# A change to a kernel

A Trainium2 kernel in raw Bass. Each change is traced through the code before it is run; then its result is given, and at the end why.

## The inputs

From the reference program:

~~~python
D_MODEL = 1024
BATCH = 1
SEQ = 256
DEPTH = 2
CHUNK = 64
Q_BLOCK = 128
N_A_LAYERS = DEPTH // 2
N_B_LAYERS = DEPTH - N_A_LAYERS
EPS = 1e-6
NEG = -1e30
A_HEADS = 16
A_HEAD_DIM = D_MODEL // A_HEADS
IDX_HEADS = 8
IDX_DIM = 64
TOPK_MAX = 256
A_IN_COLS = A_HEADS * A_HEAD_DIM + 2 * A_HEAD_DIM + IDX_HEADS * IDX_DIM + IDX_DIM + IDX_HEADS
N_BUCKETS = 32
MAX_DISTANCE = 128
B_HEADS = 16
QK_NOPE = 64
QK_ROPE = 32
QK_DIM = QK_NOPE + QK_ROPE
V_DIM = 64
KV_LORA = 256
Q_LORA = 384
ROPE_THETA = 10000.0
D_FF = 4 * D_MODEL
DEPTH_2 = 1
MLSTM_HEADS = 4
MLSTM_HEAD_DIM = D_MODEL // MLSTM_HEADS
MLSTM_WIDTH = MLSTM_HEADS * MLSTM_HEAD_DIM
MLSTM_CONV = 4
MLSTM_CHUNK = 128
ATTN_GROUPS = ((128, 1), (512, 4), (2048, 16))
ATTN_HEADS_PER_GROUP = 8
ATTN_HEAD_DIM = 64
ATTN_N_GROUPS = len(ATTN_GROUPS)
ATTN_HEADS = ATTN_N_GROUPS * ATTN_HEADS_PER_GROUP
ATTN_WIDTH = ATTN_HEADS * ATTN_HEAD_DIM
ATTN_OUT = ATTN_HEADS_PER_GROUP * ATTN_HEAD_DIM
ATTN_BLOCK = 128
def setup_inputs(seed=0):
    out = dict(first_inputs(seed))
    for name, value in second_inputs(seed + 1).items():
        if name != "x":
            out[name + "_2"] = value
    return out
def setup_inputs(seed=0):
    import zlib
    import numpy as np
    out = dict(_drawn_inputs(seed))
    spreads = {}
    factors = {'a_q_norm': 8.0,
     'a_k_norm': 8.0,
     'kv_norm': 8.0,
     'kv_lora_norm': 8.0,
     'k_norm': 8.0,
     'b_attn_norm': 8.0,
     'b_q_lora_norm': 8.0,
     'b_q_norm': 8.0,
     'norm_mix_g_2': 8.0,
     'conv_b_2': 200.0,
     'mlstm_norm_g_2': 47.006,
     'norm_ffn_g_2': 6.544,
     'rel_bias_2': 2.9,
     'norm_final_g_2': 20.171}
    for name, (base, spread) in spreads.items():
        noise = np.random.default_rng([zlib.crc32(name.encode()), seed]).standard_normal(out[name].shape)
        drawn = base * np.exp(spread * noise) if base else spread * noise
        out[name] = __import__('jax').numpy.asarray(drawn.astype(out[name].dtype))
    for name, factor in factors.items():
        out[name] = (out[name] * factor).astype(out[name].dtype)
    return out
~~~

## The kernel

This version passes the check below. Parts that the changes do not touch are left out, as marked.

~~~python
from contextlib import ExitStack
import math
import numpy as np
import concourse.bass as bass
from concourse import mybir
F32 = mybir.dt.float32
F32R = mybir.dt.float32r
BF16 = mybir.dt.bfloat16
ALU = mybir.AluOpType
ACT = mybir.ActivationFunctionType
AX = mybir.AxisListType.X
P = 128
SEQ = 256
NB = SEQ // P
D = 1024
KT = D // P
# ... lines 17 to 29 left out
M_HEADS = 4
# ... lines 31 to 81 left out
def program(nc, t):
# ... lines 83 to 87 left out
    with ctx:
# ... lines 89 to 93 left out
        xA = sb("xA", [P, 2, KT, SEQ], F32R)
# ... lines 95 to 99 left out
        ones_sq = sb("ones_sq", [P, P])
# ... lines 101 to 115 left out
        with nc.sbuf_tensor("arena", [P, 20480], F32) as arena:
            pass
        down_split = sb("down_split", [P, 4 * 3584], F32R)
        psum = ctx.enter_context(nc.psum_tensor("psum", [P, 8, 512], F32))
        tab_a = nc.dram_tensor("tab_a", (16, 512), F32, kind="Internal")
        tab_c = nc.dram_tensor("tab_c", (24, 512), F32, kind="Internal")
        skew_a = nc.dram_tensor("skew_a", (16, P, SEQ), F32, kind="Internal")
        skew_c = nc.dram_tensor("skew_c", (24, P, SEQ), F32, kind="Internal")
        def area(at, *dims, rows=P):
            n = int(np.prod(dims))
            v = arena[0:rows, at:at + n]
            if len(dims) == 2:
                v = v.rearrange("p (a b) -> p a b", b=dims[1])
            if len(dims) == 3:
                v = v.rearrange("p (a b c) -> p a b c", b=dims[1], c=dims[2])
            return v
        junk = area(2048, NB, D)
        late_junk = area(18944, 512)
        b_junk = area(18432, 512)
        done = {}
# ... lines 136 to 288 left out
        plan("norm_mean_ready", [f"{n}.ms{b}" for n in norms for b in range(2) if n not in ("A", "M0", "B", "M1")])
        plan("norm_root_ready", [f"{n}.sd{b}" for n in norms for b in range(2) if n not in ("A", "M0", "B", "M1")])
# ... lines 291 to 305 left out
        for n, e in enumerate(hi_events):
# ... lines 307 to 317 left out
        s_tab = sem("tables_stored")
# ... lines 319 to 323 left out
        act_step = sem("act_step")
# ... lines 325 to 328 left out
        plan("a_input_mean_ready", ["A.ms"])
        plan("a_input_root_ready", ["A.sd"])
# ... lines 331 to 333 left out
        plan("a_mean_ready", ["A.k.ms", "A.q.ms0", "A.q.ms1"])
        plan("a_root_ready", ["A.k.sd", "A.q.sd0", "A.q.sd1"])
# ... lines 336 to 354 left out
        plan("query_sums_ready", [f"B.q.ms{j}" for j in (0, 3)])
        plan("query_root_ready", [f"B.q.sd{j}" for j in (0, 3)])
# ... lines 357 to 370 left out
        plan("mlstm_reciprocal", [f"C.rec{h}" for h in range(M_HEADS)])
        plan("mlstm_negated_row", ["C.nm"])
        plan("mlstm_negmean", [f"C.mu{h}" for h in range(M_HEADS)])
# ... lines 374 to 409 left out
        A = {"q": area(0, NB, 1024), "sq": area(2048, NB, 1024), "qT": area(4096, KT, SEQ),
             "qiT": area(6144, 4, SEQ), "kiT": area(7168, SEQ), "kvw": area(7424, NB, 200),
             "kid": area(7824, NB, 128), "kdup": area(8080, NB, 128), "kT": area(8336, SEQ),
             "score": area(8592, NB, SEQ), "P": area(9104, 4, 384), "PT": area(10640, 2, 384),
             "o": area(12304, 4, 512), "toep": area(14352, 16, SEQ)}
        vrows = area(14352, 2, P)
        lrow_a, lrow_c = area(14608, 512, rows=16), area(19472, 512, rows=24)
        one_hot_a, one_hot_c = area(15632, 512, rows=32), area(18448, 512, rows=32)
        off_c = area(18960, 512, rows=24)
        casts = area(19984, 2, P)
        relb = area(20240, 64, rows=32)
        half_buf, sum_buf, sqr_buf = area(4096, 2, 512), area(5120, 512), area(5632, 512)
        B = {"k": area(0, NB, 2048), "q": area(4096, NB, 2048), "v": area(8192, NB, 1024),
             "kT": area(10240, 16, SEQ), "qT": area(14336, 16, SEQ), "ckv": area(18432, NB, 288),
             "R": area(19008, NB, 2 * ROPE), "Ra": area(19136, NB, 2 * ROPE), "Rb": area(19264, NB, 2 * ROPE),
             "lsq": area(19392, 288), "zsq": area(10240, 3, SEQ), "ksq": area(16384, 2 * NB, 512), "qsq": area(19680, NB, 384), "lastsq": area(17408, NB, 384),
             "P": area(4096, 4, 384), "PT": area(6144, 2, 384), "o": area(0, 4, 512)}
        C = {"qa": area(0, 12, SEQ), "ka": area(3072, 12, SEQ), "qk": area(6144, 16, SEQ),
             "vm": area(10240, NB * M_HEADS, 257), "so": area(12296, NB, 1024),
             "hm": area(14344, NB, 1024),
             "acc": area(14344, 2, SEQ), "toep": area(16392, 2, GROUPS * SEQ),
             "gT": area(16392, 2, SEQ, rows=M_HEADS), "g": area(16904, 4, SEQ, rows=M_HEADS),
             "E": area(17928, 2, 384), "ST": area(19080, 2, 384),
             "va": area(6144, NB, 1536), "gate": area(10240, 16, SEQ), "P": area(17928, 2, 1152),
             "PT0": area(14344, 2, 768), "PT1": area(9216, 2, 384), "rd": area(15880, SEQ), "y": area(16136, SEQ),
             "junk": area(19464, SEQ),
             "pa": area(0, KT, SEQ), "m": area(2048, 2, 2 * SEQ)}
        neg_row = area(16904 + 2 * SEQ, SEQ + P, rows=M_HEADS)
        ones4 = area(18184, SEQ, rows=M_HEADS)
        down_hi = [down_split[:, 7168 * j:7168 * j + 3584] for j in range(2)]
        down_lo = [down_split[:, 7168 * j + 3584:7168 * j + 7168] for j in range(2)]
        wsum = area(14336, 4, 512)
        raw_bufs = [raw[0][:, :], raw[1][:, :], down_raw[:, 0:SLOT], area(16384, SLOT),
                    landing[:, 0:SLOT], landing[:, SLOT:2 * SLOT], down_raw[:, 0:SLOT]]
# ... lines 444 to 447 left out
        gate_buf, rs_row = area(18432, 512), area(18944, SEQ)
        fin_g = area(19456, D)
        fin = area(10240, NB, D)
# ... lines 451 to 453 left out
        ss4, sd, rs, ms = st[:, 314:318], st[:, 2:4], st[:, 4:6], st[:, 0:2]
        spare = st[:, 320:321]
        hs, hd, hr = st[:, 8:40], st[:, 40:72], st[:, 72:104]
# ... lines 457 to 500 left out
        def toep_c(eng, h):
            src = skew_c.ap()[h::G_HEADS].rearrange("g p s -> p g s")
# ... lines 503 to 505 left out
        def _(pe):
            def open_bank(name, b):
                if uses[b]:
                    pe.wait_ge(read_sem[b], uses[b])
                uses[b] += 1
                bank[name], full[name], read[name] = b, (full_sem[b], uses[b]), (read_sem[b], uses[b])
                return psum[:, b, :]
# ... lines 513 to 519 left out
            def three(out, lh, ll, rh, rl, start, stop, skip=False):
                nc.tensor.matmul(out, lh, rh, start=start, stop=False, skip_group_check=skip)
                nc.tensor.matmul(out, lh, rl, start=False, stop=False, skip_group_check=skip)
                return nc.tensor.matmul(out, ll, rh, start=False, stop=stop, skip_group_check=skip)
            def feature_major(name, x, b, n=256, kt=KT, ready=None, between=None):
# ... lines 525 to 527 left out
                for nt in range(n // P):
                    bb = b + nt // 2
                    if nt % 2 == 0:
                        out = open_bank(f"{name}.{nt // 2}", bb)
                    for k in range(kt):
                        if ready and nt == 0:
                            ready(k)
                        ins = three(out[:, (nt % 2) * 256:(nt % 2) * 256 + 256],
# ... lines 536 to 542 left out
            def token_major(name, x, b, n=256, kt=KT, ready=None):
# ... lines 544 to 546 left out
                out = open_bank(f"{name}.0", b)
                for blk in range(NB):
                    for k in range(kt):
                        if ready and blk == 0:
                            ready(k)
                        ins = three(out[:, blk * 256:blk * 256 + n],
# ... lines 553 to 556 left out
            def down_products(c, xh, xl, start, stop, closing, skip=False, banks=(0, 1, 2, 3), quarters=(0, 1, 2, 3)):
                hi, lo = slot(c, 2, D)
                for quarter in quarters:
                    blk, half = quarter // 2, quarter % 2
                    for k in range(2):
                        ins = three(psum[:, banks[quarter], :], xh(k, blk), xl(k, blk),
# ... lines 563 to 567 left out
            def open_residual(tag):
                for b in range(4):
                    open_bank(f"{tag}.res{b}", res_banks.get(tag, (0, 1, 2, 3))[b])
            def residual_step(tag, j, x, ready, quarters=(0, 1, 2, 3)):
# ... lines 572 to 575 left out
                ins = down_products(c, lambda k, blk: x[:, 0, 2 * j + k, blk * P:blk * P + P],
                                    lambda k, blk: x[:, 1, 2 * j + k, blk * P:blk * P + P],
                                    j == 0, j == 3, names if j == 3 else None,
                                    banks=res_banks.get(tag, (0, 1, 2, 3)), quarters=quarters)
# ... lines 580 to 597 left out
            def norm_transposes(n):
                outs = {}
# ... lines 600 to 610 left out
            def wait_read(name):
                pe.wait_ge(*read[name])
# ... lines 613 to 647 left out
            def open_seven(n):
                for b in range(4):
                    open_bank(f"{n}.res{b}", b)
                for m in ("M1", "M5", "M6", "M7"):
                    open_bank(f"{n}.{m}", seven[m][0])
            def seven_products(s, p, order, loop=None, start=False, closing=None, part=None):
                def count(at):
                    return along([at(x) for x in loop[0]], loop[1]) if loop else at(p)
                if part in (None, 0):
# ... lines 657 to 661 left out
                for m in order:
                    b, x, w = seven[m]
                    ins = three(psum[:, b, :], xh[:, x, :], xl[:, x, :], wh[:, w, :], wl[:, w, :], start, True, True)
                    if closing and b >= 4:
                        close_bank(ins, f"{closing}.{m}")
                if part in (None, 1):
                    ins.then_inc(seven_done, 1)
            def four_products(s, n):
# ... lines 670 to 674 left out
                for blk in range(NB):
                    for half in range(2):
                        b = 2 * blk + half
                        for k in range(2):
                            cols_ = slice(512 * half, 512 * half + 512)
                            ins = three(psum[:, b, :], xh[:, 2 * k + blk, :], xl[:, 2 * k + blk, :],
                                        wh[:, k, cols_], wl[:, k, cols_], b == 0 and k == 0, k == 1, True)
                        close_bank(ins, f"{n}.res{b}")
            def mlp(i):
# ... lines 684 to 688 left out
                def up_step(c, s_count, lo_count, j2, tiles=None):
# ... lines 690 to 693 left out
                    for nt, k in tiles or ((nt, k) for nt in range(2) for k in range(KT)):
                        out = psum[:, 4 + 2 * j2 + nt, :]
                        nc.tensor.matmul(out, hi[:, k, nt * P:nt * P + P], xA[:, :, k, :], start=k == 0, stop=False)
                        ins = nc.tensor.matmul(out[:, 0:SEQ], lo[:, k, nt * P:nt * P + P], xA[:, 0, k, :],
# ... lines 698 to 711 left out
                for b in range(4):
                    open_bank(names[b], b)
# ... lines 714 to 733 left out
            def attention(L, logits, vcol, tag, between):
# ... lines 735 to 739 left out
                def outputs(h):
                    g, at = h // 4, (h % 4) * 64
                    if h % 4 == 0:
                        open_bank(f"{L}.o{g}", g % 2)
# ... lines 744 to 755 left out
                def product(j, quarters):
                    residual_step(tag, j, xA, lambda j: read[f"{L}.oT{j}"], quarters)
# ... lines 758 to 785 left out
                last_residual_step(tag, "M0" if L == "A" else "M1", xA, lambda j: read[f"{L}.oT{j}"])
            logit_bank = (4, 5, 2, 3)
            pe.wait_ge(*done["ones"])
            for _ in range(8):
                nc.tensor.matmul(psum[:, 7, 0:P], ones_sq[:, :], ones_sq[:, :], start=True, stop=True)
            pe.wait_ge(s_ident, 16)
            pe.wait_ge(s_gain, 16)
            out = open_bank("gain_a", 7)
            ins = nc.tensor.transpose(out[:, 0:KT], scales[0:KT, 0, :], ident[0:KT, 0:KT])
            close_bank(ins, "gain_a")
            for blk in range(NB):
                pe.wait_ge(s_x[blk], 16)
                for j in range(4):
                    if blk == 0:
                        open_bank(f"A.xT{j}", j)
                    for k in (j, j + 4):
                        at = ((k // 4) * 2 + blk) * P
# ... lines 803 to 810 stand in the diff
            out = open_bank("kvwi.0", 4)
            low_ready = norm_tile("A")
            tokens = [(out[:, blk * 256:blk * 256 + 200], slice(blk * P, blk * P + P)) for blk in range(NB)]
            for part in range(2):
                if part:
                    pe.wait_ge(hi_sem, high[c])
                for blk, (o, t_) in enumerate(tokens):
                    for k in range(4 * part, 4 * part + 4):
                        pe.wait_ge(*done[f"A.hi{k}"])
                        nc.tensor.matmul(o, xA[:, 0, k, t_], hi[:, k, :], start=k == blk == 0, stop=False,
                                         skip_group_check=True)
                    for k in range(4 * part, 4 * part + 4):
                        low_ready(k)
                        nc.tensor.matmul(o, xA[:, 1, k, t_], hi[:, k, :], start=False, stop=False, skip_group_check=True)
            weights(c)
            for o, t_ in tokens:
                for k in range(KT):
                    ins = nc.tensor.matmul(o, xA[:, 0, k, t_], lo[:, k, :], start=False, stop=k == KT - 1,
# ... lines 829 to 832 left out
            out = open_bank("tab_a", 6)
            ins = nc.tensor.matmul(out[0:16, :], relb[:, 0:16], one_hot_a, start=True, stop=True)
            close_bank(ins, "tab_a")
            feature_major("qi0", xA, 5)
            pe.wait_ge(*done["A.kid"])
            transposed("A.kiT", 6, [A["kid"][:, blk, :] for blk in range(NB)])
            def dots(heads, banks):
                for h, b in zip(heads, banks):
                    open_bank(f"A.dots{h}", b)
                for two in (heads[0:2], heads[2:4]):
                    for blk, c0, w in ((0, 0, 128), (1, 128, 256)):
                        for h in two:
                            r0 = (h % 2) * 64
                            ins = nc.tensor.matmul(psum[:, bank[f"A.dots{h}"], c0:c0 + w],
                                                   A["qiT"][r0:r0 + 64, h // 2, blk * P:blk * P + P],
                                                   A["kiT"][r0:r0 + 64, 0:w], start=True, stop=True)
                            if blk == NB - 1:
                                close_bank(ins, f"A.dots{h}")
            def first_dots():
                wait_read("qi0.0")
                wait_read("A.kiT")
                dots((0, 1, 2, 3), (2, 3, 6, 7))
            pe.wait_ge(s_vrow_pool, 16 * N_VROW)
            out = open_bank("vecs", 7)
            nc.tensor.transpose(out[:, 0:V_CW], vrows[0:V_CW, 0, :], ident[0:V_CW, 0:V_CW])
# ... lines 858 to 878 stand in the diff
                        chunk_done[c] = full[f"q{j}.1"]
                    else:
                        ins.then_inc(step_sem, 1)
                        steps[0] += 1
                        chunk_done[c] = (step_sem, steps[0])
            def query_transposes(j, banks):
                pe.wait_ge(*done[f"A.qn{j}"])
# ... lines 886 to 895 stand in the diff
            pe.wait_ge(*done["A.mask1"])
            pe.wait_ge(*done["A.ident"])
            def logits_a(i):
                pair = (2 * i, 2 * i + 1)
                for h in pair:
                    open_bank(f"A.h{h}.S", logit_bank[h % 4])
# ... lines 902 to 915 left out
            out = open_bank("tab_c", 1)
            nc.tensor.matmul(out[0:24, :], relb[:, 16:40], one_hot_c, start=True, stop=False)
            ins = nc.tensor.matmul(out[0:24, :], ident[0:24, 0:24], off_c, start=False, stop=True)
            close_bank(ins, "tab_c")
            def between_a(i):
                if i == 1:
                    query_transposes(1, (6, 7))
# ... lines 923 to 929 left out
            outs = [open_bank(f"B.z{nt}", nt) for nt in range(3)]
            for part in range(2):
                c = index[f"dq{'ab'[part]}"]
                hi, lo = slot(c, 4, 384)
                weights(c)
                for k, nt in ([(k, nt) for k in range(4) for nt in range(3)], [(k, nt) for nt in range(3) for k in range(4)])[part]:
                    kk = 4 * part + k
                    if nt == 0:
                        pe.wait_ge(*done[f"B.qlo{kk}"])
                    ins = three(outs[nt][:, 0:SEQ], hi[:, k, nt * P:nt * P + P], lo[:, k, nt * P:nt * P + P],
                                xB[:, 0, kk, :], xB[:, 1, kk, :], kk == 0, kk == KT - 1)
                    if kk == KT - 1:
                        close_bank(ins, f"B.z{nt}")
                if part:
# ... lines 944 to 948 left out
            outs = []
            for part in range(2):
                c = index[f"dkv{'ab'[part]}"]
                hi, lo = slot(c, 4, 288)
                weights(c)
                for blk in range(NB):
                    if part == 0:
                        outs.append(open_bank(f"B.dkv{blk}", (3, 7)[blk]))
                    for k in range(4):
                        kk = 4 * part + k
                        if blk == 0:
                            if kk % 4 < 2:
                                pe.wait_ge(*done[f"B.klo{kk}"])
                            else:
                                wait_read(f"B.xT{2 * (kk // 4) + kk % 2}")
                        ins = three(outs[blk][:, 0:288], xA[:, 0, kk, blk * P:blk * P + P], xA[:, 1, kk, blk * P:blk * P + P],
                                    hi[:, k, :], lo[:, k, :], kk == 0, kk == KT - 1)
                    if part:
                        close_bank(ins, f"B.dkv{blk}")
                if part:
# ... lines 969 to 975 left out
            def queries_b(j, banks, between=None):
# ... lines 977 to 979 left out
                for blk, b in enumerate(banks):
                    out = open_bank(f"uq{j}.{blk}", b)
                    for k in range(3):
                        ins = three(out[:, 0:384], cqT[:, 0, k, blk * P:blk * P + P], cqT[:, 1, k, blk * P:blk * P + P],
# ... lines 984 to 988 left out
            def keys_values(g, banks):
# ... lines 990 to 992 left out
                for i, b in enumerate(banks):
                    blk, half = i // 2, i % 2
                    out = open_bank(f"ukv{g}.{i}", b)
                    for k in range(2):
                        ins = three(out, ckvT[:, 0, k, blk * P:blk * P + P], ckvT[:, 1, k, blk * P:blk * P + P],
# ... lines 998 to 1009 left out
            def keys_turned(us, banks):
                pe.wait_ge(*read[f"ukv{us[0] // 4}.3"])
                pe.wait_ge(*done[f"B.kr{us[0] // 4}"])
                for u, b in zip(us, banks):
                    heads_turned("k", u, b)
            def queries_turned(us, banks):
                for u, b in zip(us, banks):
# ... lines 1017 to 1023 left out
            out = open_bank("B.zz", 2)
            for blk in range(NB):
                for nt in range(3):
                    ins = nc.tensor.matmul(out[:, blk:blk + 1], B["zsq"][:, nt, blk * P:blk * P + P], ones_sq[:, 0:1],
# ... lines 1028 to 1064 left out
            def token_part(name, part, banks, ready=None):
# ... lines 1066 to 1071 left out
                for blk in range(NB):
                    for k in range(4):
                        kk = 4 * part + k
# ... lines 1075 to 1292 left out
        def _(sp):
# ... lines 1294 to 1389 left out
        def _(pool):
# ... lines 1391 to 1394 left out
            def run(ins, then=None):
                if then is None:
                    n_pool[0] += 1
                    then = (pool_step, n_pool[0])
                ins.then_inc(then[0], 1)
                pool.wait_ge(*then)
# ... lines 1401 to 1468 left out
        def _(act):
            n_act = [0]
            def run(out, in_, func, then=None, **kw):
                ins = nc.scalar.activation(out, in_, func, **kw)
                if then is None:
                    n_act[0] += 1
                    then = (act_step, n_act[0])
                ins.then_inc(then[0], 1)
                act.wait_ge(*then)
# ... lines 1478 to 1536 left out
            def final_norm():
                run(spare, ident[:, 0:1], ACT.Sqrt)
                for b in range(NB):
                    for i in (2 * b, 2 * b + 1):
                        act.wait_ge(*read[f"F.res{i}"])
                        run(junk[:, b, (i % 2) * 512:(i % 2) * 512 + 512], hres[:, b, (i % 2) * 512:(i % 2) * 512 + 512],
                            ACT.Square, done[f"Z.ss{b}"] if i % 2 else None, accum_out=ss4[:, i:i + 1])
                    act.wait_ge(*done[f"Z.ms{b}"])
                    run(sd[:, b:b + 1], ss4[:, 2 * b:2 * b + 1], ACT.Sqrt, done[f"Z.sd{b}"],
                        bias=ms[:, b:b + 1], scale=1.0 / D)
# ... lines 1547 to 1549 left out
            def late_norm(n, tag, behind_high=None):
                for k in range(KT):
# ... lines 1552 to 1556 left out
                    nc.scalar.activation(xA[:, 0, k, :], psum[:, late_bank[n][2 * (k // 4) + k % 2], at:at + 256],
# ... lines 1558 to 1601 left out
            def shift_rows(tab, skew, n):
                act.dma_start(skew.ap(), bass.AP(tab.ap().tensor, P - 1, [[512, n], [-1, P], [1, SEQ]])).then_inc(s_skew, 16)
# ... lines 1604 to 1609 left out
            run(spare, ident[:, 0:1], ACT.Sqrt)
            act.wait_ge(*read["gain_a"])
            for k in range(KT):
# ... lines 1613 to 1616 left out
                nc.scalar.activation(xA[:, 0, k, :], psum[:, k % 4, (k // 4) * 256:(k // 4) * 256 + 256], ACT.Copy,
# ... lines 1618 to 1628 left out
            for b in range(NB):
                for i in (2 * b, 2 * b + 1):
                    run(junk[:, b, (i % 2) * 512:(i % 2) * 512 + 512], hres[:, b, (i % 2) * 512:(i % 2) * 512 + 512],
                        ACT.Square, done[f"A.ss{b}"] if i % 2 else None, accum_out=ss4[:, i:i + 1])
            act.wait_ge(*read["tab_a"])
            act.dma_start(tab_a.ap(), lrow_a).then_inc(s_tab, 16)
            act.wait_ge(*done["A.ms"])
            run(sd, ms, ACT.Sqrt, done["A.sd"])
# ... lines 1637 to 1644 stand in the diff
            def index_relu(h):
                act.wait_ge(*full[f"A.dots{h}"])
                v = psum[:, bank[f"A.dots{h}"], 0:384]
# ... lines 1648 to 1653 stand in the diff
            for h in range(4):
                index_relu(h)
            evac_a("qi1.0", A["qiT"][:, 2:4, :])
            for h in range(4, IDX_HEADS):
                index_relu(h)
# ... lines 1659 to 1667 left out
            def query_root(j):
                act.wait_ge(*done[f"A.q.ms{j}"])
                v = hd.rearrange("p (a h) -> p a h", h=16)[:, :, 8 * j:8 * j + 8]
                run(v, v, ACT.Sqrt, done[f"A.q.sd{j}"])
# ... lines 1672 to 1684 left out
            def out_high(L, g):
                act.wait_ge(*full[f"{L}.oT{g}"])
                v = xA[:, 0, 2 * g:2 * g + 2, :]
                run(v, bank_view(f"{L}.oT{g}", v), ACT.Copy, done[f"{L}.oT{g}.hi"])
            def heads(L, tag, between, behind=0):
                split_at = {"A": {6: 1, 10: 2}, "B": {2: 0, 5: 1, 9: 2}}[L]
                for h in range(16):
# ... lines 1692 to 1695 left out
                    for blk, c0, w in ((0, 0, 128), (1, 128, 256)):
# ... lines 1697 to 1699 left out
                                done[f"A.h{h}.exp"] if blk else None, bias=mx[:, c:c + 1], scale=-1.0,
                                accum_out=den[:, at:at + 1])
                        else:
                            run(B["P"][:, h % 4, c0:c0 + w], psum[:, bank[f"B.h{h}.S"], c0:c0 + w], ACT.Exp,
                                read[f"B.h{h}.S"] if blk else None, bias=nmx[:, c:c + 1],
# ... lines 1705 to 1710 stand in the diff
            def between_a(h):
                if h == 2:
                    query_turned(2)
                if h == 4:
# ... lines 1715 to 1723 stand in the diff
            run(spare, ident[:, 0:1], ACT.Sqrt)
            split_to("dkva")
            for g, (x, v) in enumerate(((xB, V_B), (xA, V_KV))):
                for k in range(KT):
# ... lines 1728 to 1766 left out
            def key_root(g):
                act.wait_ge(*done[f"B.k.ms{g}"])
                v = khd[:, 16 * g:16 * g + 16]
                run(v, v, ACT.Sqrt, done[f"B.k.sd{g}"])
            def query_root_b(j):
                act.wait_ge(*done[f"B.q.ms{j}"])
                v = hd.rearrange("p (a h) -> p a h", h=16)[:, :, 4 * j:4 * j + 4]
                run(v, v, ACT.Sqrt, done[f"B.q.sd{j}"])
# ... lines 1775 to 1794 left out
            run(ckroot, ckd, ACT.Sqrt, done["B.ckroot"])
# ... lines 1796 to 1820 left out
            v = hd.rearrange("p (a h) -> p a h", h=16)[:, :, 4:16]
            run(v, v, ACT.Sqrt, done["B.q.sd3"])
# ... lines 1823 to 1827 left out
            run(spare, ident[:, 0:1], ACT.Sqrt)
            late_norm("C", "M1")
            for b in range(NB):
                act.wait_ge(*done[f"C.ms{b}"])
                run(sd[:, b:b + 1], ms[:, b:b + 1], ACT.Sqrt, done[f"C.sd{b}"])
# ... lines 1833 to 1872 left out
            def mlstm(h):
                act.wait_ge(*full[f"C.L{h}"])
                e, b = C["E"][:, h % 2, :], bank[f"C.L{h}"]
                run(e[:, 0:256], psum[:, b, 0:256], ACT.Exp, bias=acol[:, h:h + 1])
                run(e[:, 256:384], psum[:, b, 256:384], ACT.Exp, read[f"C.L{h}"], bias=acol[:, 4 + h:5 + h])
            def mlstm_tail(h):
# ... lines 1879 to 1881 left out
                        read[f"C.n{h}{blk}"], scale=mrec[:, blk * 4 + h:blk * 4 + h + 1],
                        accum_out=msum[:, blk * 4 + h:blk * 4 + h + 1])
                act.wait_ge(*done[f"C.mu{h}"])
                for blk in range(NB):
                    run(C["junk"], C["hm"][:, blk, h * 256:h * 256 + 256],
# ... lines 1887 to 1895 stand in the diff
            for j in range(1, 6):
                ahead(f"ka{j}")
            for k in range(KT):
                if k % 2 == 0:
                    act.wait_ge(*full[f"C.hT{k // 2}"])
# ... lines 1901 to 1905 left out
            def exponentials(h):
                for b, (c0, w) in enumerate(((0, 384), (384, 768))):
# ... lines 1908 to 1953 left out
            for k in range(4):
                act.wait_ge(*done[f"C.m{k}"])
                run(xA[:, 0, 2 * k:2 * k + 2, :].rearrange("p a b -> p (a b)"), C["m"][:, k % 2, :], ACT.Copy,
# ... lines 1957 to 1964 left out
            for b in range(NB):
                act.wait_ge(*done[f"F.ms{b}"])
                run(sd[:, b:b + 1], ms[:, b:b + 1], ACT.Sqrt, done[f"F.sd{b}"])
# ... lines 1968 to 1977 left out
            def split_loop(cs, r):
                pairs = [chunk_done[prev_split[c]] for c in cs]
                split_one(cs[0], along([landed[c] for c in cs], r), (pairs[0][0], along([v for _, v in pairs], r)))
# ... lines 1981 to 2007 left out
        def _(dve):
            n_dve = [0]
            V = nc.vector
            def run(ins, then=None):
                if then is None:
                    n_dve[0] += 1
                    then = (dve_step, n_dve[0])
                ins.then_inc(then[0], 1)
                dve.wait_ge(*then)
# ... lines 2017 to 2023 left out
            def low_of(name):
                low_part(index[name])
# ... lines 2026 to 2092 left out
            def mean_square(n, b):
                dve.wait_ge(*done[f"{n}.ss{b}"])
                run(V.tensor_tensor(ms[:, b:b + 1], ss4[:, 2 * b:2 * b + 1], ss4[:, 2 * b + 1:2 * b + 2], ALU.add))
                run(V.tensor_scalar(ms[:, b:b + 1], ms[:, b:b + 1], 1.0 / D, EPS, ALU.mult, ALU.add),
                    done[f"{n}.ms{b}"] if n in ("C", "F") else None)
            def late_norm(n, tag, behind_low=None):
                for i in (0, 1, 2, 3) if n == "C" else (0, 2, 1):
                    residual_add(tag, i)
                for k in range(KT):
# ... lines 2102 to 2106 left out
                    ins = V.scalar_tensor_tensor(xA[:, 1, k, :], psum[:, late_bank[n][b], at:at + 256],
                                                 vec(gain_of[n][0] + k), f(xA[:, 0, k, :]), ALU.mult, ALU.subtract)
# ... lines 2109 to 2115 left out
                for b in range(NB):
                    if n != "F":
                        mean_square(n, b)
                    if n in ("C", "F"):
                        dve.wait_ge(*done[f"{n}.sd{b}"])
                        run(V.reciprocal(late_scale[:, b:b + 1], sd[:, b:b + 1]))
                        run(V.tensor_scalar(scales[:, b, :], ident[:, :], late_scale[:, b:b + 1], None, ALU.mult),
                            done[f"{n}.dg{b}"])
                    else:
                        run(V.reciprocal(late_scale[:, b:b + 1], ms[:, b:b + 1]))
            def final_norm():
                def mean(b):
                    dve.wait_ge(*done[f"Z.ss{b}"])
                    run(V.tensor_scalar(ms[:, b:b + 1], ss4[:, 2 * b + 1:2 * b + 2], 1.0 / D, EPS, ALU.mult, ALU.add),
                        done[f"Z.ms{b}"])
                def factor(b):
                    dve.wait_ge(*done[f"Z.sd{b}"])
                    run(V.reciprocal(rs[:, b:b + 1], sd[:, b:b + 1]), done["Z.rs1"] if b else None)
# ... lines 2134 to 2185 left out
            run(V.memset(ones_sq[:, :], 1.0), done["ones"])
            dve.wait_ge(*full["gain_a"])
            run(V.tensor_copy(gain_a, bk("gain_a", 0, KT)), read["gain_a"])
            for k in range(KT):
                dve.wait_ge(*done[f"A.hi{k}"])
                ins = V.scalar_tensor_tensor(xA[:, 1, k, :], psum[:, k % 4, (k // 4) * 256:(k // 4) * 256 + 256],
                                             gain_a[:, k:k + 1], f(xA[:, 0, k, :]), ALU.mult, ALU.subtract)
                ins.then_inc((done[f"A.lo{k}"] if k < 4 else read[f"A.xT{k - 4}"])[0], 1)
            low_of("kvwi")
# ... lines 2195 to 2204 left out
            run(V.tensor_tensor(ms, ss4[:, 0::2], ss4[:, 1::2], ALU.add))
            run(V.tensor_scalar(ms, ms, 1.0 / D, EPS, ALU.mult, ALU.add), done["A.ms"])
            dve.wait_ge(*done["A.sd"])
            run(V.reciprocal(rs, sd), done["A.rs"])
# ... lines 2209 to 2212 left out
                run(V.tensor_scalar(A["kid"][:, blk, :].rearrange("p (a b) -> p a b", b=64),
                                    src[:, 128:192].unsqueeze(1).to_broadcast([P, 2, 64]), rs[:, blk:blk + 1], None,
                                    ALU.mult), done["A.kid"] if blk else None)
            for blk in range(NB):
# ... lines 2217 to 2232 stand in the diff
            for h in range(IDX_HEADS):
                dve.wait_ge(*done[f"A.relu{h}"])
                for blk, c0, w in ((0, 0, 128), (1, 128, 256)):
                    r_ = bk(f"A.dots{h}", c0, c0 + w)
                    s_, wc = score[:, blk, 0:w], kvw[:, blk, 192 + h:193 + h]
                    then = read[f"A.dots{h}"] if blk else None
# ... lines 2239 to 2249 left out
            def query_mean(j):
                run(V.tensor_scalar(halves(hd, j), halves(hs, j), 1.0, A_DIM * EPS, ALU.mult, ALU.add), done[f"A.q.ms{j}"])
            def query_factor(j):
                dve.wait_ge(*done[f"A.q.sd{j}"])
                run(V.reciprocal(halves(hr, j), halves(hd, j)), done[f"A.q.rs{j}"])
# ... lines 2255 to 2279 left out
            def out_low(L, g):
                hi_lo = [xA[:, i, 2 * g:2 * g + 2, :].rearrange("p a b -> p (a b)") for i in range(2)]
                dve.wait_ge(*done[f"{L}.oT{g}.hi"])
                run(V.tensor_tensor(hi_lo[1], bk(f"{L}.oT{g}", 0, 512), f(hi_lo[0]), ALU.subtract), read[f"{L}.oT{g}"])
            def heads(L, row_min, between):
                for h in range(16):
                    if L == "B" and h == 0:
# ... lines 2287 to 2298 stand in the diff
                if L == "A":
                    low_of("wo3")
                out_low(L, 3)
            dve.wait_ge(s_toep_a, 16)
# ... lines 2303 to 2306 left out
                    run(V.tensor_tensor_reduce(out=A["P"][:, h % 4, c0:c0 + w], in0=bk(f"A.h{h}.S", c0, c0 + w),
                                               in1=A["toep"][:, h, 256 - w:256], scale=1.0, scalar=3e38,
                                               op0=ALU.add, op1=ALU.min, accum_out=mx[:, at:at + 1]),
                        read[f"A.h{h}.S"] if blk else None)
# ... lines 2311 to 2328 left out
            low_of("dqa")
            for i in range(4):
                residual_add("M0", i)
            for g, (x, v) in enumerate(((xB, V_B), (xA, V_KV))):
# ... lines 2333 to 2335 left out
                    V.scalar_tensor_tensor(x[:, 1, k, :], psum[:, late_bank["B"][b], at:at + 256], vec(v + k),
                                           f(x[:, 0, k, :]), ALU.mult, ALU.subtract).then_inc(
                        (done[f"B.{'qk'[g]}lo{k}"] if g == 0 or k % 4 < 2 else read[f"B.xT{b}"])[0], 1)
# ... lines 2339 to 2344 left out
            def input_mean(b):
                dve.wait_ge(*done[f"B.ss{b}"])
                run(V.tensor_tensor(ms[:, b:b + 1], ss4[:, 2 * b:2 * b + 1], ss4[:, 2 * b + 1:2 * b + 2], ALU.add))
            low_of("dkvb")
# ... lines 2349 to 2352 left out
            run(V.tensor_scalar(ms, ms, 1.0 / D, EPS, ALU.mult, ALU.add))
            run(V.reciprocal(rmean, ms))
            run(V.tensor_scalar(qbase, ms, EPS * QK_DIM * EPS, None, ALU.mult))
            run(V.tensor_scalar(ckd[:, 0:2], ms, EPS, None, ALU.mult))
# ... lines 2357 to 2365 left out
            low_of("ukv0")
# ... lines 2367 to 2383 left out
            def query_means(j, n=1):
                for blk in range(NB):
                    c = blk * 16 + 4 * j
                    run(V.tensor_scalar(hd[:, c:c + 4 * n], hs[:, c:c + 4 * n], qbase[:, blk:blk + 1], None, ALU.add),
                        done[f"B.q.ms{j + n - 1}"] if blk else None)
            def query_factor_b(j, n=1):
                dve.wait_ge(*done[f"B.q.sd{j + n - 1}"])
                a, b = [v.rearrange("p (a h) -> p a h", h=16)[:, :, 4 * j:4 * j + 4 * n] for v in (hr, hd)]
                run(V.reciprocal(a, b))
            def key_sums(g):
                for blk in range(NB):
# ... lines 2395 to 2398 left out
                    run(V.tensor_scalar(khd[:, c:c + 8], khs[:, c:c + 8], kbase[:, blk:blk + 1], 1.0 / QK_DIM,
                                        ALU.add, ALU.mult), done[f"B.k.ms{g}"] if blk else None)
            def key_scale(g):
                dve.wait_ge(*done[f"B.k.sd{g}"])
# ... lines 2403 to 2526 left out
            def mlstm(h):
                dve.wait_ge(*read[f"C.L{h}"])
                dve.wait_ge(*full[f"C.S{h}"])
                run(V.scalar_tensor_tensor(C["ST"][:, h % 2, :], bk(f"C.S{h}", 0, 384), 256 ** -0.5, C["E"][:, h % 2, :],
                                           ALU.mult, ALU.mult), read[f"C.S{h}"])
                attention_copy(f"qa{h}")
                for blk in range(NB):
                    c = blk * 4 + h
                    dve.wait_ge(*full[f"C.n{h}{blk}"])
                    d = bk(f"C.n{h}{blk}", 256, 257)
                    run(V.tensor_scalar(mden[:, c:c + 1], d, -1.0, ecol[:, c:c + 1], ALU.mult, ALU.max))
                    run(V.tensor_scalar(mden[:, c:c + 1], d, mden[:, c:c + 1], None, ALU.max))
                    run(V.reciprocal(mrec[:, c:c + 1], mden[:, c:c + 1]), done[f"C.rec{h}"] if blk else None)
                dve.wait_ge(*read[f"C.n{h}1"])
                run(V.tensor_scalar(mmu[:, h::4], msum[:, h::4], -1.0 / 256, None, ALU.mult), done[f"C.mu{h}"])
# ... lines 2542 to 2733 left out
~~~

## The check

Each version is built for the chip and then run in the instruction-level simulator with its race detector on. The run must end, and the outputs must be finite and agree with the reference within bounds. A version can fail by a data race, a semaphore race, a deadlock, NaN or inf, wrong values, a read of memory that it has not written, or a refusal by the build. The simulator fills memory that was never written with NaN and refuses most reads of bytes that still belong to an earlier tile.

## Change 1, to the kernel above

~~~diff
--- before.py
+++ after.py
@@ -803,8 +803,6 @@
                         ins = nc.tensor.transpose(psum[:, j, at:at + P], hres[:, blk, k * P:k * P + P], ident[:, :])
                     if blk == NB - 1:
                         close_bank(ins, f"A.xT{j}")
-            for _ in range(8):
-                nc.tensor.matmul(psum[:, 5, 0:P], ones_sq[:, :], ones_sq[:, :], start=True, stop=True)
             c = index["kvwi"]
             hi, lo = slot(c, KT, 200)
             pe.wait_ge(*done["A.first"])
@@ -858,21 +856,21 @@
             ins = nc.tensor.transpose(out[:, V_CW:V_ROWS], vrows[0:64, 1, :], ident[0:64, 0:64])
             close_bank(ins, "vecs")
             feature_major("qi1", xA, 1, between=first_dots)
-            wait_read("qi1.0")
-            dots((4, 5, 6, 7), (4, 5, 0, 2))
             def queries(j, banks, before_last=None):
-                outs = [open_bank(f"q{j}.{blk}", b) for blk, b in enumerate(banks)]
                 for part in range(2):
                     c = index[f"q{j}{'ab'[part]}"]
                     hi, lo = slot(c, 4, 512)
                     weights(c)
-                    for blk in range(NB):
+                    for blk, b in enumerate(banks):
+                        if part == 0:
+                            open_bank(f"q{j}.{blk}", b)
                         if part and blk and before_last:
                             before_last()
                         for k in range(4):
                             kk = 4 * part + k
-                            ins = three(outs[blk], xA[:, 0, kk, blk * P:blk * P + P], xA[:, 1, kk, blk * P:blk * P + P],
+                            ins = three(psum[:, b, :], xA[:, 0, kk, blk * P:blk * P + P], xA[:, 1, kk, blk * P:blk * P + P],
                                         hi[:, k, :], lo[:, k, :], kk == 0, kk == KT - 1)
+                            yield
                         if part:
                             close_bank(ins, f"q{j}.{blk}")
                     if part:
@@ -886,10 +884,17 @@
                 for i, b in enumerate(banks):
                     transposed(f"A.qT{2 * j + i}", b, [A["q"][:, blk, k * P:k * P + P]
                                                        for k in (4 * j + 2 * i, 4 * j + 2 * i + 1) for blk in range(NB)])
-            queries(0, (3, 6))
+            first_queries = queries(0, (3, 6))
+            for _ in range(2):
+                next(first_queries)
+            wait_read("qi1.0")
+            dots((4, 5, 6, 7), (4, 5, 0, 2))
+            for _ in first_queries:
+                pass
             pe.wait_ge(*done["A.kdup"])
             transposed("A.kT", 5, [A["kdup"][:, blk, :] for blk in range(NB)])
-            queries(1, (1, 7), lambda: query_transposes(0, (0, 6)))
+            for _ in queries(1, (1, 7), lambda: query_transposes(0, (0, 6))):
+                pass
             wait_read("A.kT")
             for j in range(2):
                 wait_read(f"A.qT{j}")
@@ -1637,8 +1642,6 @@
             split_to("q0a")
             act.wait_ge(s_tab, 16)
             shift_rows(tab_a, skew_a, 16)
-            act.wait_ge(*done["A.k.ms"])
-            run(hd[:, 0:2], hd[:, 0:2], ACT.Sqrt, done["A.k.sd"])
             def evac_a(name, out, **kw):
                 act.wait_ge(*full[name])
                 run(out, bank_view(name, out), ACT.Copy, read[name], **kw)
@@ -1648,6 +1651,8 @@
                 run(v, v, ACT.Relu, done[f"A.relu{h}"], scale=A_DIM ** -0.5 * IDX_HEADS ** -0.5)
             evac_a("qi0.0", A["qiT"][:, 0:2, :])
             evac_a("A.kiT", A["kiT"])
+            act.wait_ge(*done["A.k.ms"])
+            run(hd[:, 0:2], hd[:, 0:2], ACT.Sqrt, done["A.k.sd"])
             act.wait_ge(*full["vecs"])
             run(vecs[:, :], psum[:, bank["vecs"], 0:V_ROWS], ACT.Copy, read["vecs"])
             split_to("q0b")
@@ -1705,6 +1710,9 @@
                                 scale=hr[:, blk * 16 + h:blk * 16 + h + 1], accum_out=den[:, at:at + 1])
                     if h - behind in (8, 12):
                         out_high(L, (h - behind - 8) // 4)
+                if L == "A":
+                    act.wait_ge(s_tab, 32)
+                    shift_rows(tab_c, skew_c, 24)
                 out_high(L, 2)
                 split_to(f"{tag}3")
                 out_high(L, 3)
@@ -1715,9 +1723,6 @@
                     act.wait_ge(*full["tab_c"])
                     run(lrow_c, psum[0:24, bank["tab_c"], :], ACT.Copy, read["tab_c"])
                     act.dma_start(tab_c.ap(), lrow_c).then_inc(s_tab, 16)
-                if h == 11:
-                    act.wait_ge(s_tab, 32)
-                    shift_rows(tab_c, skew_c, 24)
             heads("A", "wo", between_a)
             mlp(0)
             split_to("dqb")
@@ -1887,9 +1892,11 @@
                         ACT.Square, done["C.var"] if h == M_HEADS - 1 and blk else None,
                         bias=mmu[:, blk * 4 + h:blk * 4 + h + 1], accum_out=mvar[:, blk * 4 + h:blk * 4 + h + 1])
             act.wait_ge(*read["C.cols"])
+            mlstm(0)
             for h in range(M_HEADS):
-                mlstm(h)
                 ahead(f"qa{h}" if h < M_HEADS - 1 else "ka1")
+                if h < M_HEADS - 1:
+                    mlstm(h + 1)
                 mlstm_tail(h)
             act.wait_ge(*done["C.hms"])
             run(mrstd, mrstd, ACT.Sqrt, done["C.hsd"])
@@ -2217,16 +2224,16 @@
                 src = bk("kvwi.0", blk * 256, blk * 256 + 200)
                 run(V.tensor_scalar(kvw[:, blk, :], src, rs[:, blk:blk + 1], None, ALU.mult),
                     read["kvwi.0"] if blk else None)
+            low_of("qi1")
             run(V.tensor_tensor(kn[:, :, 0:64], kvw[:, :, 0:64], kvw[:, :, 0:64], ALU.mult))
             run(V.tensor_reduce(hs[:, 0:2], kn[:, :, 0:64], AX, ALU.add))
             run(V.tensor_scalar(hd[:, 0:2], hs[:, 0:2], 1.0 / A_DIM, EPS, ALU.mult, ALU.add), done["A.k.ms"])
-            low_of("qi1")
-            low_of("q0a")
             dve.wait_ge(*done["A.k.sd"])
             run(V.reciprocal(hr[:, 0:2], hd[:, 0:2]))
             run(V.tensor_scalar(hr[:, 0:2], hr[:, 0:2], -1.0, None, ALU.mult))
             run(V.tensor_tensor(kn[:, :, 0:64], kvw[:, :, 0:64], up2(hr[:, 0:2], 64), ALU.mult))
             run(V.tensor_copy(kn[:, :, 64:128], kn[:, :, 0:64]), done["A.kdup"])
+            low_of("q0a")
             run(V.memset(far, 2.9e38))
             run(V.tensor_copy(ident_bf[:, :], ident[:, :]), done["A.ident"])
             score = A["score"]
@@ -2287,12 +2294,14 @@
                         turned(L, 0)
                     if h < 13:
                         row_min(h + 3)
+                    if L == "A" and h == 8:
+                        out_low(L, 0)
                     if L == "A" or h:
                         turned(L, h)
                     between(h)
                     if h in (5, 9, 13):
                         normed_out(L, (h - 5) // 4)
-                    if h in (8, 12):
+                    if h == 12 or (h == 8 and L == "B"):
                         out_low(L, (h - 8) // 4)
                 out_low(L, 2)
                 normed_out(L, 3)
~~~

### Trace

1. The diff, in order.
 - PE: eight unread matmuls into bank 5 go.
 - PE: `queries` becomes a generator. Each bank opens at its first use, and `dots((4, 5, 6, 7), (4, 5, 0, 2))` moves behind the first two k steps of q0.0 (bank 3).
 - PE: the callers drain the generators.
 - ACT: the `A.k.sd` root moves behind the evacuations of qi0.0 and A.kiT.
 - ACT: `shift_rows(tab_c, skew_c, 24)` moves from h == 11 to the end of the A heads.
 - ACT: `mlstm(h + 1)` is issued before `mlstm_tail(h)` (C["E"], banks of C.L and C.n).
 - DVE: `low_of("qi1")` goes ahead of the k statistic, and `low_of("q0a")` behind `A.kdup`.
 - DVE: for A, `out_low(L, 0)` goes ahead of `turned(L, 8)`.

2. Removed matmuls. They wrote `psum[:, 5, 0:P]` without `open_bank`, so no use count included them. The next user, `feature_major("qi0", xA, 5)`, opens the bank itself, and its first product carries the start flag. The `done["ones"]` wait stays with the earlier warm-up. Nothing read those results.

3. Generator mechanics. The first `next` runs q0a's `weights(c)`, opens q0.0 on bank 3, issues k = 0 and stops. The second issues k = 1. The dots follow. Draining gives k = 2, 3, then blk 1 opens q0.1 on bank 6, then part 1 runs k 4..7 for both blocks. Is every instruction still issued? Yes: the `for _ in first_queries` and `for _ in queries(1, ...)` loops run both to exhaustion. `steps[0]` grows at the end of part 0 as before, and dots add nothing to `step_sem`. The inner `c` is local to the generator.

4. Accumulation. q0.0 is left open in bank 3 while dots write 4, 5, 0 and 2. The Trainium skill's PSUM page states that a `first_mm` clears only its own bank, over the quadrants written. No dots group enters bank 3, so k = 0 and 1 survive. Row tiles at r0 = 0 and 64 use different banks within each pair, and q0.0's is a third bank.

5. Can the new order stall on a bank? q0.0 on bank 3 needs A.dots1 read. DVE does that at h = 1 of the score loop, after `A.relu1`; ACT issues relus 0..3 before `evac_a("qi1.0", ...)`, so relu1 needs none of dots 4..7. Dots6 on bank 0 and dots7 on bank 2 keep their earlier owners; bank 2 needs dots0, read at h = 0. q0.1 on bank 6 needs dots2, read at h = 2. ACT reaches relu4 after qi1.0; dots4 comes after two k steps of q0.0, which need only q0a and dots1. No cycle.

6. Weights of q0a now precede dots 4..7. Its low part is made by `low_of("q0a")` after `A.kdup`, still ahead of the score loop. Its high part is ACT's `split_to("q0a")`, ahead of everything moved. DVE reaches that low part once `A.k.sd` arrives; does ACT's root depend on PE past that point? It follows evac qi0.0 and A.kiT. On PE those come before `vecs`, qi1 and q0, and A.kiT needs `A.kid`, which DVE writes earlier. The chain is qi0, kiT, root, kdup, q0a low, q0.0; it is acyclic.

7. Semaphore order there. `a_mean_ready` counts A.k.ms, q.ms0, q.ms1 and `a_root_ready` the same for roots; k stays first on each engine. The low parts remain qi1, then q0a. DVE still waits `A.k.sd` before reading hd[:, 0:2], and ACT still waits `A.k.ms` before writing it. The counts are unaltered.

8. q1. q1.0 opens bank 1, with qi1.0 already waited for. q1.1 opens bank 7 in part 0, and the transposes of `query_transposes(0, (0, 6))` come in part 1 before blk 1. Bank 7's previous holder is A.dots3 and bank 6's is q0.1; neither read needs q1. Closed by the open-time wait `pe.wait_ge(read_sem[b], uses[b])`.

9. tab_c shift. The store raises s_tab to 32 in `between_a`, and the wait for 32 moved together with the shift. Could lrow_c (19472..19983) be overwritten before the store is done? B["lsq"] starts at 19392 and runs to 19679, so it overlaps. The new wait comes before `out_high(2)` and `mlp(0)`, hence before B. C["toep"] at 16392 lies under B["qT"] (14336..18431), so its loads belong after B attention, later than the shift. SP's wait lines are left out; nothing printed makes the A heads depend on skew_c.

10. mLSTM on ACT. New order: mlstm(0), ahead(qa0), mlstm(1), tail(0), ahead(qa1), mlstm(2), tail(1), ahead(qa2), mlstm(3), tail(2), ahead(ka1), tail(3). E has two slots. Does mlstm(2) overwrite slot 0 while DVE reads it for head 0? tail(0) comes first and waits `done["C.mu0"]`; DVE raises that after the multiply that reads E slot 0. For mlstm(3) and slot 1, tail(1) waits C.mu1 likewise. mlstm(1) writes slot 1 for the first time. `ones4` (18184..18439) overlaps both slots, 18184..18311 in slot 0 and 18312..18439 in slot 1, so a read of the same row pending at mlstm(1) would already meet mlstm(0), which kept its place.

11. Could mlstm(1) hang? It needs full C.L1 before tail(0) frees C.n00 and C.n01. That holds if PE issues L1 without needing those banks back. The PE lines for C are left out, so its bank choice cannot be settled. The printed DVE order shows attention work between S{h} and n{h}, compatible with L running ahead. No printed line shows a cycle.

12. out_low at h == 8. It waits `A.oT0.hi`, which ACT raises after exp of head 8 (behind = 0). Exp 8 needs row_min(8), done by DVE at h = 5. oT0 needs normed_out(0), also at h = 5. The PE place of oT0 is left out; only if it followed outputs(8), or shared a bank behind head 8's turned P, would this stall. DVE has issued row_min(11) by then, so ACT is not starved. B keeps its condition through `h == 8 and L == "B"`, and h == 12 is the same for both; out_low(0) runs once per L.

13. Weighing. No buffer loses its ordering, and no count changes. The riskiest new access is ACT's early write of E in `mlstm(h + 1)`, closed for h = 1 and 2 by the wait for `C.mu{h - 1}` in the preceding tail. What remains is a possible stall at C.L{h+1} or at out_low(0), in lines left out. The forecast is a pass, with deadlock as the main alternative.

Verdict before the run: it passes the check (chance of passing: 72 in 100).

### Result

The version failed with a data race.

~~~text
RaceCondition: Single-core race (core 0)
WRITE(arena) without proper synchronization with prior op WRITE(arena) which is Activation instruction #457, but this WRITE is only synchronized with Activation instructions through #456.
Prior Instruction I-8293 : ACT Activation wait:S[mlstm_negmean]>=1 out=[dt.float32@arena_set+19464:[[20480, 128], [1, 256]], dt.float32@st_set+264:[[496, 128], [1, 1]]] in=[dt.float32@arena_set+14344:[[20480, 128], [1, 256]], dt.float32@st_set+256:[[496, 128], [1, 1]], 1, 0] func=ActivationFunctionType.Square  update:S[act_step]++1
Current Instruction I-10298 : DVE TensorScalarPtr wait:S[bank1_full]>=26 out=[dt.float32@arena_set+19464:[[20480, 128], [1, 384]]] in=[dt.float32@psum_set+512:[[4096, 128], [1, 384]], 0.0625, dt.float32@arena_set+18312:[[20480, 128], [1, 384]]] op0=AluOpType.mult reverse0=False op1=AluOpType.mult reverse1=False apply_transpose=False is_tensor_scalar_addr=False is_scalar_tensor_tensor=True is_tensor_tensor_scan=False negate_second_output=False  update:S[bank1_read]++1
~~~

## Trying a fix

The prior write is ACT's `Square` in `mlstm_tail(0)` (`mlstm_negmean` at 1) into `C["junk"]`, 19464..19719. The current write is DVE's product in `mlstm(1)`: its in1, 18312, is E slot 1, and its output, 19464..19847, is slot 1 of `C["ST"]` (19080 + 384). DVE waits only for `read["C.L1"]` and `full["C.S1"]`. Before the change ACT raised the former after tail(0); with `mlstm(h + 1)` ahead of `mlstm_tail(h)` it comes first, so the scratch write can destroy ST before PE reads it. Head 3 and tail(2) meet alike. The repair must separate the buffers. A DVE wait for the tail would give back the overlap; E ends at 18695 and ST starts at 19080, so 256 columns fit between.

~~~diff
--- before.py
+++ after.py
@@ -433,5 +433,5 @@
              "va": area(6144, NB, 1536), "gate": area(10240, 16, SEQ), "P": area(17928, 2, 1152),
              "PT0": area(14344, 2, 768), "PT1": area(9216, 2, 384), "rd": area(15880, SEQ), "y": area(16136, SEQ),
-             "junk": area(19464, SEQ),
+             "junk": area(18696, SEQ),
              "pa": area(0, KT, SEQ), "m": area(2048, 2, 2 * SEQ)}
         neg_row = area(16904 + 2 * SEQ, SEQ + P, rows=M_HEADS)
~~~

Junk at 18696..18951 touches neither E nor ST, so both the head 1 and head 3 races go. It still lies under `gate_buf`, the first columns of `rs_row`, and slot 0 of `C["P"]`. E slot 1 and ST slot 0 already overwrite the first two before tail(0); P is likely written after `C.var`. That left-out order, and the PE bank order for C.L1, are the remaining risks. No semaphore count or arena total changes, so a pass is likely. Chance of passing: 82 in 100.

The patched version passed the check.

The run confirms that separating scratch from `C["ST"]` removes the race, at heads 1 and 3 together; it was not run on a chip. The patch cures the fault and gives up none of the change. The forecast's "already overwrite the first two" is false for the columns that junk takes: E stops at 18695 and ST starts at 19080. That `C["P"]` comes after `C.var` was a guess at left-out lines; the uses of `gate_buf` and `rs_row` are left out too, so the printed code alone does not show that the new range is free. The try's "must separate the buffers" is too strong: a DVE wait that covers the tail's scratch writes would also remove the race, but would order the product behind the tail again.

## Why change 1 failed

A wait on another engine's semaphore does not cover what that engine issues after the increment. ACT's `run` waits for each instruction, so before the change `dve.wait_ge(*read[f"C.L{h}"])` covered the preceding tail's scratch writes too. A chip is exposed to the same race: the Trainium skill's architecture page calls unsynchronised access by independent engines a real hazard. Not run on a chip.

The trace in hindsight. Step 10 missed it. It tested one shared buffer, "E has two slots", and asked only about `C["E"]` and `ones4`; step 1 had already listed just "C["E"], banks of C.L and C.n" for this hunk. The scratch output of the tail was never compared with what DVE's `mlstm` writes. Step 10 also did not ask which order DVE had inherited from `read["C.L1"]` following the tail.

Step 13's "No buffer loses its ordering" is therefore false, and so is its "What remains is a possible stall": the race on the scratch remained. The stalls raised in steps 11 and 12 do not occur in the simulator: the patched version keeps those orders, and it ran to the end.

To carry over. When one engine's work for the next iteration is hoisted above the current iteration's tail, list every buffer that the tail reads or writes, scratch outputs included. Compare its address range with what other engines access after waiting on the hoisted work's semaphore. Where ranges overlap and at least one side writes, some other wait must order the two, or the ranges must be separated.
